# A change to a kernel

A Trainium2 kernel in raw Bass. Each change is traced through the code before it is run; then its result is given, and at the end why.

## The inputs

From the reference program:

~~~python
D_MODEL = 1024
BATCH = 1
SEQ = 256
DEPTH = 2
DEC_BATCH = 1
DEC_SEQ = 64
PAST_LEN = 512
CHUNK = 64
QBLOCK = 128
HEAD_DIM = 64
GROUP_WIDTH = D_MODEL // 4
N_GH = GROUP_WIDTH // HEAD_DIM
RMS_EPS = 1e-6
ROPE_THETA = 10000.0
LRU_WIDTH = GROUP_WIDTH
LRU_BLOCKS = N_GH
LRU_BLOCK = LRU_WIDTH // LRU_BLOCKS
CONV_W = 4
LRU_C = 8.0
MLA_HEADS = N_GH
MLA_Q_RANK = GROUP_WIDTH
MLA_KV_RANK = GROUP_WIDTH // 2
MLA_NOPE = HEAD_DIM
MLA_ROPE = HEAD_DIM // 2
MLA_V = HEAD_DIM
RET_HEADS = N_GH
RET_DK = HEAD_DIM
RET_DV = HEAD_DIM
MLSTM_HEADS = N_GH
MLSTM_DK = HEAD_DIM
MLSTM_DV = HEAD_DIM
FFN_HIDDEN = -(-8 * D_MODEL // (3 * 256)) * 256
IN_SIZES = (LRU_WIDTH, LRU_WIDTH,
            MLA_Q_RANK, MLA_KV_RANK, MLA_ROPE,
            RET_HEADS * RET_DK, RET_HEADS * RET_DK, RET_HEADS * RET_DV, RET_HEADS * RET_DV,
            MLSTM_HEADS * MLSTM_DK, MLSTM_HEADS * MLSTM_DK, MLSTM_HEADS * MLSTM_DV, MLSTM_HEADS * MLSTM_DV,
            2 * MLSTM_HEADS)
~~~

The reference program's inputs, by name, type and shape:

~~~text
x_prompt: float32 [1, 256, 1024]
x_sample: float32 [1, 64, 1024]
cache_mla_ckv: float32 [2, 1, 512, 128]
cache_mla_krope: float32 [2, 1, 512, 32]
state_lru_h: float32 [2, 1, 256]
state_lru_conv: float32 [2, 1, 3, 256]
state_ret: float32 [2, 1, 4, 64, 64]
state_mlstm_C: float32 [2, 1, 4, 64, 64]
state_mlstm_n: float32 [2, 1, 4, 64]
state_mlstm_m: float32 [2, 1, 4]
norm_mix: float32 [2, 1024]
w_in: float32 [2, 1024, 2984]
lru_conv_w: float32 [2, 4, 256]
lru_conv_b: float32 [2, 256]
lru_wa: float32 [2, 4, 64, 64]
lru_ba: float32 [2, 256]
lru_wx: float32 [2, 4, 64, 64]
lru_bx: float32 [2, 256]
lru_lambda: float32 [2, 256]
mla_q_norm: float32 [2, 256]
mla_wq_b: float32 [2, 256, 384]
mla_qn_norm: float32 [2, 64]
mla_qr_norm: float32 [2, 32]
mla_kv_norm: float32 [2, 128]
mla_kr_norm: float32 [2, 32]
mla_wkv_b: float32 [2, 128, 512]
mla_kn_norm: float32 [2, 64]
mlstm_b_if: float32 [2, 8]
out_norm: float32 [2, 1024]
w_out: float32 [2, 1024, 1024]
norm_ffn: float32 [2, 1024]
w_gu: float32 [2, 1024, 5632]
w_down: float32 [2, 2816, 1024]
~~~

## The kernel

This version passes the check below. Parts that the changes do not touch are left out, as marked.

~~~python
from contextlib import ExitStack
import numpy as np
import concourse.bass as bass
from concourse import mybir
ALU = mybir.AluOpType
ACT = mybir.ActivationFunctionType
AX = mybir.AxisListType
F32 = mybir.dt.float32
P = 128
D = 1024
KT = D // P
SEQ, DEC, PAST = 256, 64, 512
# ... lines 13 to 17 left out
H, HD = 4, 64
# ... lines 19 to 49 left out
def constants():
# ... lines 51 to 74 left out
    put("negmask", np.where(ok, 0.0, NEG))
# ... lines 76 to 159 left out
def build(nc, I, O):
    with ExitStack() as ctx:
# ... lines 162 to 164 left out
        def sem(name):
            if name not in sems:
                sems[name] = ctx.enter_context(nc.semaphore(name))
            return sems[name]
# ... lines 169 to 171 left out
        def C(name, rows=P):
            a, n = cat[name]
            return cst[0:rows, a:a + n]
        ident = C("ident")
# ... lines 176 to 232 left out
        r2b = [view(bstart + (1280 + h * T if h < 3 else 2560), T) for h in range(H)]
# ... lines 234 to 248 left out
        work = sb("work", [P, WORK])
# ... lines 250 to 264 left out
        dmx = part(512)
# ... lines 266 to 307 left out
        before = {}
# ... lines 309 to 336 left out
        def need(eng, name, l, n, k=None):
            assert per.setdefault(name, n) == n, name
            eng.wait_ge(sem(name), l * n + (n if k is None else k))
        def stepper(eng, chain):
            def step(ins, name=None, bank_read=None):
                if bank_read is not None:
                    use, l = bank_read
                    k = banks[use][0]
                    ins.then_inc(read[k], 1)
                    eng.wait_ge(read[k], l * nfill[k] + order[use])
                    return
                k = name or chain
                made[k] = made.get(k, 0) + 1
                ins.then_inc(sem(k), 1)
                eng.wait_ge(sem(k), made[k])
# ... lines 352 to 367 left out
        SMALL = []
# ... lines 369 to 386 left out
        GAINS, ROWLOADS, SMALL, CIN = SMALL[0], SMALL[1:], [], []
# ... lines 388 to 408 left out
        NTABLES = 16 * (len(SMALL[5::2]) + 1)
# ... lines 410 to 483 left out
        def _(pool):
# ... lines 485 to 489 left out
                if i < MSLOTS:
                    wait_filled(pool, "co3", l)
                else:
                    wait_used(pool, MIX_CHUNKS[i - MSLOTS], l)
                if i == 1:
                    need(pool, "h_sums", l, 4)
                wait_chunk(pool, name, l)
                a11, a12, a21, a22 = w[:, :, 0, 0, :], w[:, :, 1, 0, :], w[:, :, 0, 1, :], w[:, :, 1, 1, :]
                tt = nc.gpsimd.tensor_tensor
                step(tt(s3, a11, a21, ALU.subtract))
                step(tt(a21, a21, a22, ALU.add))
                step(tt(s2, a21, a11, ALU.subtract))
                step(tt(s4, a12, s2, ALU.subtract), "mixed")
            for n, t in enumerate((rows[:, :], cin[:, :, :, :, :], ct[:, :, :, :], wa[:, :, :, :], wx[:, :, :, :])):
                nc.gpsimd.memset(t, 0.0).then_inc(sem("cleared_small"), 1)
            nout = [0]
            def out(dst, src):
                nout[0] += 1
                pool.dma_start(dst, src, allow_slow_non_contiguous=True).then_inc(sem("out_done"), 16)
            def out_wait(mark):
                pool.wait_ge(sem("out_done"), 16 * mark)
            def load_latents(l):
                pool.dma_start(pckv[:, :, :], I["cache_mla_ckv"][l, 0].rearrange("(a p) c -> p a c", p=P)).then_inc(
                    sem("latents_loaded"), 16)
                pool.dma_start(wqb[:, :, :], I["mla_wq_b"][l].rearrange("(k p) n -> p k n", p=P)).then_inc(
                    sem("latents_loaded"), 16)
                pool.dma_start(wkvb[:, :], I["mla_wkv_b"][l]).then_inc(sem("latents_loaded"), 16)
            for l in range(DEPTH):
                if l == 0:
                    for n in range(2):
                        pool.wait_ge(sem("squared"), 2 * n + 2)
                        step(nc.gpsimd.tensor_tensor(hT[:, 2 * n, 0:T], hT[:, 2 * n, 0:T], hT[:, 2 * n + 1, 0:T], ALU.add),
                             "sq_pairs")
                    wait_chunk(pool, "ql", 0)
                    load_latents(0)
                    pool.wait_ge(sem("cleared_small"), 5)
                    for cdst, csrc in CIN:
                        pool.dma_start(cdst, csrc, allow_slow_non_contiguous=True).then_inc(sem("cin_loaded"), 16)
                    c1 = cat["negmask"][0]
                    pool.dma_start(cst[:, 2 * P:c1], I["consts"][:, 2 * P:c1]).then_inc(sem("consts_loaded"), 16)
                    for cdst, csrc in SMALL[0:4]:
                        pool.dma_start(cdst, csrc, allow_slow_non_contiguous=True).then_inc(sem("consts_loaded"), 16)
                    for cdst, csrc in SMALL[5::2]:
                        pool.dma_start(cdst, csrc, allow_slow_non_contiguous=True).then_inc(sem("tables_loaded"), 16)
                    pool.dma_start(cst[:, c1:], I["consts"][:, c1:]).then_inc(sem("tables_loaded"), 16)
                need(pool, "ckv_new", l, 1)
                out(O["p_ckv"][l, 0].rearrange("(t p) c -> p t c", p=P), ckvn[:, 0:2, :])
                out(O["s_ckv"][l, 0], ckvn[0:DEC, 2, :])
                need(pool, "krope_new", l, 1)
                out(O["p_krope"][l, 0].rearrange("(t p) c -> p t c", p=P), krr[:, 0:2, :])
                out(O["s_krope"][l, 0], krr[0:DEC, 2, :])
                need(pool, "m_rows", l, 1)
                pool.wait_ge(sem("tables_loaded"), NTABLES + 32 * l)
                for h in range(H):
                    arrived = sem("tables_loaded") if h < 2 else sem("latents_loaded")
                    pool.dma_start(r2b[h], r2[h:h + 1, :].unsqueeze(1).broadcast_to([1, P, T])).then_inc(arrived, 16)
                out(O["p_mm"][l].rearrange("b h -> h b"), mro[:, SEQ - 1:SEQ])
                out(O["s_mm"][l].rearrange("b h -> h b"), mro[:, T - 1:T])
                need(pool, "q_ready", l, 1)
                both, first = slice(QD, QD + 2), slice(QD, QD + 1)
                for x, n, masked, val in ((kT, KTILES * P, 64, NEG), (qT, TP, 0, 1.0)):
                    step(nc.gpsimd.memset(x[both, 0:n], 0.0))
                    step(nc.gpsimd.memset(x[both, P + masked:P + masked + 64], val))
                    step(nc.gpsimd.memset(x[first, P + masked:P + masked + 64], 0.0))
                    step(nc.gpsimd.memset(x[first, masked:masked + 64], val))
                pool.wait_ge(sem("out_done"), 16 * nout[0])
                now_made(pool, "b_out")
                def rotate(n):
                    p = n % 2
                    t2 = dmx[:, 0:T]
                    need(pool, "raw_c", l, 4, n + 1)
                    for q in range(4):
                        to, of = slice(32 * q, 32 * q + 32), slice(32 * (q ^ 1), 32 * (q ^ 1) + 32)
                        step(nc.gpsimd.tensor_copy(t2[to], raws[n][of]))
                    step(nc.gpsimd.tensor_tensor(t2, t2, C("sin_f"), ALU.mult))
                    step(nc.gpsimd.tensor_tensor(raws[n], raws[n], C("cos_f"), ALU.mult))
                    if n < 2:
                        for a in range(2):
                            rs = slice(a * HD, (a + 1) * HD)
                            step(nc.gpsimd.tensor_tensor(qh[rs, 2 * p + a, :], raws[n][rs], t2[rs], ALU.add),
# ... lines 570 to 575 stand in the diff
                            pool.wait_ge(sem("tables_loaded"), NTABLES)
                        need(pool, "decay_d", l, H)
                        wait_filled(pool, f"ds{H - 1}", l)
# ... lines 579 to 584 stand in the diff
                                out(O[pre + "_mC"][l, 0, h], sst[0:HD, h % 2, s, :])
                                out(O[pre + "_mn"][l, :, h, :], sst[HD:HD + 1, h % 2, s, :])
                            else:
                                out(O[pre + "_ret"][l, 0, h], sst[0:HD, h % 2, s, :])
                        pool.wait_ge(sem("out_done"), 16 * nout[0])
                        now_made(pool, "state_out")
                need(pool, "lru_x_in", l, 1)
                for s, (pre, e) in enumerate((("p", SEQ), ("s", 323))):
                    for k in range(2):
                        out(O[pre + "_lru_conv"][l, 0, :, k * P:(k + 1) * P].rearrange("j p -> p j"),
                            xpad[:, k, e:e + 3])
                need(pool, "lru_scanned", l, 1)
                for s, (pre, e) in enumerate((("p", SEQ - 1), ("s", AW - 1))):
                    for k in range(2):
                        out(O[pre + "_lru_h"][l, :, k * P:(k + 1) * P].rearrange("b p -> p b"),
                            ah[:, k, e:e + 1])
                pool.wait_ge(sem("out_done"), 16 * nout[0])
                now_made(pool, "a_out")
                if l + 1 < DEPTH:
                    wait_filled(pool, "kv2", l)
                    load_latents(l + 1)
                for i in range(MIXES):
                    mix_weights(l, i)
                if l + 1 < DEPTH:
                    wait_filled(pool, f"yc{NQ - 1}", l)
                    for t, val in ((qh[HD:P, 0::2, :], 0.0), (qh[0:HD, 1::2, :], 0.0), (kf[:, :, T:TP], 0.0),
                                   (wt[:, :, T:576], 0.0), (qg[:, :, DEC:P], 0.0), (vaug[:, :, :, HD:HD + 1], 1.0)):
                        step(nc.gpsimd.memset(t, val), "recleared")
            pool.wait_ge(sem("out_done"), 16 * nout[0])
        @block.tensor
        def _(pe):
            mm = nc.tensor.matmul
            def fill(ins, use):
                ins.then_inc(filled[banks[use][0]], 1)
            pe.wait_ge(sem("set_up"), 1)
            for _ in range(WARM):
                mm(ps[:, 7, 0:P], dmx[:, 0:P], dmx[:, 0:P], start=True, stop=True)
            pe.wait_ge(sem("x_cleared"), 1)
            def turn_x(ks):
                pe.wait_ge(sem(f"x_loaded{ks[0] // (KT // 2)}"), 64 if ks[0] == 0 else 48)
                for k in ks:
                    for t in range(NT):
                        ins = nc.tensor.transpose(ps[:, k, t * P:(t + 1) * P], xtm[:, t, k * P:(k + 1) * P], ident)
                    ins.then_inc(sem("pre_filled"), 1)
            turn_x(range(0, KT // 2))
            turn_x(range(KT // 2, KT))
            claim(pe, "ms1", 0)
            for n, k in enumerate((0, 2, 4, 5, 6, 7)):
                if n < 2:
                    pe.wait_ge(sem("sq_pairs"), n + 1)
                else:
                    need(pe, "squared", 0, 2 * KT, k + 1)
                ins = mm(bank("ms1", 0, T), C("ones"), hT[:, k, 0:T], start=(k == 0), stop=(k == KT - 1))
            fill(ins, "ms1")
            def norm_sum(use, l):
                claim(pe, use, l)
                for n, k in enumerate((0, KT - 2, KT - 1)):
                    if k >= KT - 2:
                        need(pe, "squared", l, 2 * KT, k + 1)
                    else:
                        pe.wait_ge(sem("sq_six"), l)
                    ins = mm(bank(use, 0, T), C("ones"), hT[:, k, 0:T], start=(n == 0), stop=(k == KT - 1))
                fill(ins, use)
            def feature(use, l, name, c, m, wait_h=False, ks=range(KT)):
                if ks[0] == 0:
                    claim(pe, use, l)
                    wait_chunk(pe, name, l)
                w = chunk(name, l, 256)
                for k in ks:
                    if wait_h:
                        need(pe, "normed", l, KT, k + 1)
                    ins = mm(bank(use, 0, T, m), w[:, k, c:c + m], hT[:, k, 0:T], start=(k == 0), stop=(k == KT - 1))
                if ks[-1] == KT - 1:
                    fill(ins, use)
            def value_tiles(which, l, p):
                u = f"{which}t{p}"
                claim(pe, u, l)
                need(pe, "v_raw", l, 4, (0 if which == "mv" else 2) + p + 1)
                if which == "rv":
                    need(pe, "wt_pad", l, 1)
# ... lines 665 to 706 left out
            def past_latents(l):
                claim(pe, "cpT", l)
                pe.wait_ge(sem("latents_loaded"), 48 + 80 * l)
# ... lines 710 to 712 left out
            for l in range(DEPTH):
# ... lines 714 to 776 left out
                for t in range(NT):
                    ins = mm(bank("qms", t, 1), qls[:, 0, t * P:(t + 1) * P], C("ones")[:, 0:1], start=True, stop=True)
# ... lines 779 to 787 left out
                if l == 0:
                    pe.wait_ge(sem("small_loaded"), 16 * len(SMALL[4::2]))
                    pe.wait_ge(sem("tables_loaded"), NTABLES)
# ... lines 791 to 807 left out
                mm(bank("gx", 0, H), C("ones", H), r3[:, DEC:DEC + H], start=True, stop=True)
                for p in range(2):
                    ins = mm(bank("gx", H + p * DEC, DEC), C("pairrow", H)[:, p * P:(p + 1) * P], r3[:, 0:DEC],
# ... lines 811 to 844 left out
                for h in range(H):
# ... lines 846 to 856 left out
                    head_out(f"do{h}", l, h, "w_d", HD + 1, ct[:, l, h, :], qg[:, h, :], True)
# ... lines 858 to 951 left out
                for t in range(2):
                    claim(pe, f"am{t}", l)
                    fill(mm(bank(f"am{t}", 0, AW), C("headmean"), an[:, t, :], start=True, stop=True), f"am{t}")
# ... lines 955 to 977 left out
                def first_units():
# ... lines 979 to 983 left out
                    def squares_sum(k, n):
                        need(pe, "squared", l, 2 * KT, KT + k + 1)
                        return mm(bank("ms2", 0, T), C("ones"), hT[:, k, 0:T], start=(n == 0), stop=(n == 1))
# ... lines 987 to 1105 left out
        def _(act):
# ... lines 1107 to 1143 left out
            for l in range(DEPTH):
# ... lines 1145 to 1153 left out
                        kv = bank(u, 0, 512).rearrange("p (h e) -> p h e", h=H)
                        step(A(vb[:, i, :, :], kv[:, :, HD:], ACT.Copy), "vb_ready")
                        if n0 + n > 0:
                            need(act, "k_ms", l, KTILES, n0 + n)
                        step(A(ksq[:, :, :], kv[:, :, 0:HD], ACT.Square), "k_squared")
                def latent_squares(p):
                    wait_filled(act, f"ql{p}", l)
                    step(A(qls[:, p, 0:T], bank(f"ql{p}", 0, T), ACT.Square), "qlat_sq")
                need(act, "arena_b", l, 1)
                if l > 0:
                    key_stats(PAST_TILES[0:2], 0)
                latent_squares(0)
                if l > 0:
                    key_stats(PAST_TILES[2:], 2)
                if l == 0:
                    past_copy(0)
                latent_squares(1)
                if l == 0:
                    key_stats(PAST_TILES, 0)
                need(act, "kvr_ms", l, 1)
                step(A(small[:, 0:NT], small[:, 8:8 + NT], ACT.Ln, scale=1.0 / KVR, bias=eps_c[:, :]))
                step(A(small[:, 3:3 + NT], small[:, 11:11 + NT], ACT.Ln, scale=1.0 / ROPE, bias=eps_c[:, :]))
                step(A(small[:, 0:6], small[:, 0:6], ACT.Exp, scale=-0.5), "kvr_rstd")
                if l == 0:
                    act.wait_ge(sem("cols_ready"), 2)
                need(act, "gif_abs", l, 1)
                step(A(lfr[:, :], lfr[:, :], ACT.Exp, scale=-1.0))
                step(A(lfr[:, :], lfr[:, :], ACT.Ln, bias=one_c[0:H, :]), "gif_ln")
                if l == 0:
                    act.wait_ge(sem("lam"), 1)
                    A(lamt[:, 1, :], lamt[:, 0, :], ACT.Exp, scale=-1.0).then_inc(sem("lam_exp"), 1)
                def value_raw(u, p):
                    wait_filled(act, u, l)
                    step(A(wt[:, p, 0:T], bank(u, 0, T), ACT.Copy), "v_raw")
                    now_read(act, u)
                def value_copy(which, grp, p):
                    u = f"{which}t{p}"
                    wait_filled(act, u, l)
                    step(A(vaug[:, :, 2 * p:2 * p + 2, 0:HD],
                           bank(u, 0, NT * P).rearrange("p (t h e) -> p t h e", t=NT, h=2), ACT.Copy), f"vaug_{grp}")
                    now_read(act, u)
                for p in range(2):
                    value_raw(f"mv{p}", p)
                wait_filled(act, "cnT", l)
                step(A(ckvT[:, 0:3 * P], bank("cnT", 0, 3 * P), ACT.Copy), "ckvT")
                now_read(act, "cnT")
                wait_filled(act, "qms", l)
                rsqrt_(l, small[:, 16:16 + NT], bank("qms", 0, NT), QR, name="qlat_rstd", use="qms")
                for p in range(2):
                    value_copy("mv", "d", p)
                need(act, "q_copied", l, 1)
                step(A(qsq[:, :, :, :].rearrange("p t h e -> p (t h e)"),
                       qtm[:, :, :, :].rearrange("p t h e -> p (t h e)"), ACT.Square), "q_squared")
                need(act, "q_ms", l, 1)
                step(A(small[:, 20:32], small[:, 44:56], ACT.Ln, scale=1.0 / HD, bias=eps_c[:, :]))
                step(A(small[:, 32:44], small[:, 56:68], ACT.Ln, scale=1.0 / ROPE, bias=eps_c[:, :]))
                step(A(small[:, 20:44], small[:, 20:44], ACT.Exp, scale=-0.5), "q_rstd")
                for p in range(2):
                    wait_filled(act, f"mk{p}", l)
                    step(A(kf[:, p, 0:T], bank(f"mk{p}", 0, T), ACT.Copy, scale=0.125), "mk_ready")
                    now_read(act, f"mk{p}")
                key_stats(range(3), KTILES - 3)
                need(act, "gate_arg", l, 2)
                sigmoid(gate[:, :, :].rearrange("p t n -> p (t n)"), one_c[:, :], "gate_d")
                need(act, "k_ms", l, KTILES)
                rsqrt_(l, small[:, 100:128], small[:, 72:100], HD, name="k_rstd")
                wait_filled(act, "rT", l)
                step(A(ctm[:, :, :].rearrange("p t h -> p (t h)"), bank("rT", 0, 12), ACT.Copy))
                step(A(em[:, :, :].rearrange("p t h -> p (t h)"), bank("rT", 12, 12), ACT.Exp), bank_read=("rT", l))
                wait_filled(act, "gx", l)
                step(A(glb[:, :], bank("gx", 0, H + 2 * DEC), ACT.Exp), "glb")
                now_read(act, "gx")
                wait_filled(act, "mkt", l)
                step(A(ktm[:, :, :].rearrange("p t n -> p (t n)"), bank("mkt", 0, NT * G), ACT.Copy), "ktm_d")
                now_read(act, "mkt")
                def raw_copy(n):
                    u = ("rq0", "rq1", "rk0", "rk1")[n]
                    wait_filled(act, u, l)
                    step(A(raws[n], bank(u, 0, T), ACT.Copy, scale=1.0 if n < 2 else 0.125), "raw_c")
                    now_read(act, u)
# ... lines 1234 to 1239 stand in the diff
                    step(A(d[:, 448:512], dmx[:, 448:512], ACT.Exp, bias=ctm[:, 2, h:h + 1]), "decay_d")
                    if h > 0:
                        raw_copy(h)
                def keys_copy(h):
                    wait_filled(act, f"bk{h}", l)
                    if h > 0:
                        wait_filled(act, f"bs{h - 1}", l)
                    step(A(kT[0:QD, :], bank(f"bk{h}", 0, KTILES * P, QD), ACT.Copy), "kT")
                    now_read(act, f"bk{h}")
                def exponentials(h):
                    need(act, "probs_max", l, H, h + 1)
                    if h > 0:
                        wait_filled(act, f"bp{h - 1}", l)
                    for n, (a, w_) in enumerate(((0, 128), (128, 256), (448, 576))):
                        ins = A(pr[:, a:a + w_], bank(f"bs{h}", a, w_), ACT.Exp,
                                bias=small[:, 128 + 3 * h + n:129 + 3 * h + n],
                                accum_out=small[:, 140 + 3 * h + n:141 + 3 * h + n])
                        step(ins, "probs" if n == 2 else None)
                    now_read(act, f"bs{h}")
                def probs_copy(h):
                    wait_filled(act, f"bp{h}", l)
                    if h > 0:
                        wait_filled(act, f"bo{h - 1}", l)
                    u = f"bp{h}"
                    step(A(pT[:, 0:384], bank(u, 0, 384), ACT.Copy))
                    step(A(pT[0:64, 384:512], bank(u, 384, 128, 64), ACT.Copy))
                    step(A(pT[:, 512:1024], bank(u, 512, 512), ACT.Copy), "pT")
                    now_read(act, u)
                def conv_input(k):
                    step(A(xpad[:, k, 259:262], cols[:, ROWS["conv0"] + l * 6 + k:ROWS["conv0"] + l * 6 + k + 5:2], ACT.Copy))
                    wait_filled(act, f"lx{k}", l)
                    step(A(xpad[:, k, 3:259], bank(f"lx{k}", 0, SEQ), ACT.Copy))
                    step(A(xpad[:, k, 262:326], bank(f"lx{k}", SEQ, DEC), ACT.Copy), "xpad")
                    now_read(act, f"lx{k}")
                def gelu_input(k):
                    wait_filled(act, f"lg{k}", l)
                    step(A(lg[:, k, 0:SEQ], bank(f"lg{k}", 0, SEQ), ACT.Copy))
                    step(A(lg[:, k, AS:AW], bank(f"lg{k}", SEQ, DEC), ACT.Copy), "lg")
                    now_read(act, f"lg{k}")
                keys_copy(0)
                wait_filled(act, f"do{H - 1}", l)
                value_raw("rv0", 0)
                keys_copy(1)
                exponentials(0)
                need(act, "yms_d", l, 1)
                rsqrt_(l, yst[:, 1, :], yst[:, 0, :], HD, name="yrstd_d")
                value_raw("rv1", 1)
                probs_copy(0)
                exponentials(1)
                keys_copy(2)
                value_copy("rv", "c", 0)
                conv_input(0)
                probs_copy(1)
                value_copy("rv", "c", 1)
                exponentials(2)
                keys_copy(3)
                conv_input(1)
                probs_copy(2)
                exponentials(3)
                probs_copy(3)
                need(act, "ri_arg", l, 4)
                sigmoid(ri[:, :, :, :].rearrange("p g k n -> p (g k n)"), one_c[:, :], "ri")
                wait_filled(act, "rkt", l)
                step(A(ktm[:, :, :].rearrange("p t n -> p (t n)"), bank("rkt", 0, NT * G), ACT.Copy), "ktm_c")
                now_read(act, "rkt")
                need(act, "yms_b", l, 1)
                rsqrt_(l, yst[:, 4, :], yst[:, 3, :], HD, name="yrstd_b")
                fl = lambda x: x[:, :, :].rearrange("p k n -> p (k n)")
                need(act, "ay", l, 1)
                step(A(fl(aw), fl(ay), ACT.Exp), "aw")
                step(A(fl(an), fl(aw), ACT.Ln), "an")
                need(act, "rg_arg", l, 2)
                sigmoid(raw[:, 0:2, :].rearrange("p k n -> p (k n)"), one_c[:, :], "rg_sig")
                gelu_input(0)
                if l == 0:
                    act.wait_ge(sem("lam"), 2)
                for t in range(2):
                    step(A(aa[:, t, :], ri[:, 0, t, :], ACT.Exp, scale=c8[:, 2 * l + t:2 * l + t + 1]))
                need(act, "ln_args", l, 1)
                step(A(fl(ln3), fl(ln3), ACT.Ln), "ln_done")
# ... lines 1320 to 1369 left out
        def _(dve):
            step = stepper(dve, "dve_chain")
            v = nc.vector
            step(v.memset(dmx[:, 0:P], 0.0), "set_up")
# ... lines 1374 to 1390 left out
            def rope_t(x, out, heads):
                c2 = C("cos_t").rearrange("p (t n) -> p t n", t=NT)
                sn = C("sin_t").rearrange("p (t n) -> p t n", t=NT)
# ... lines 1394 to 1400 left out
            def group_tail(l, grp, y, stat):
# ... lines 1402 to 1404 left out
                step(v.tensor_reduce(yst[:, stat, :], ysq[:, :, :, :].rearrange("p t h e -> p (t h) e"), AX.X, ALU.add),
                     f"yms_{grp}")
            def group_tail2(l, grp, y, stat):
                need(dve, f"yrstd_{grp}", l, 1)
                yv = y[:, :, :, :].rearrange("p t h e -> p (t h) e")
                step(v.tensor_tensor(yv, yv, yst[:, stat + 1, :].unsqueeze(2).broadcast_to([P, NT * H, HD]), ALU.mult),
                     f"y_{grp}")
# ... lines 1412 to 1449 left out
            for l in range(DEPTH):
# ... lines 1451 to 1499 left out
                                     bcn[:, l, 0:KVR].unsqueeze(1).broadcast_to([P, NT, KVR]), ALU.mult), "ckv_new")
                for p in range(2):
                    wait_filled(dve, f"mo{p}", l)
                    step(v.tensor_scalar(gate[:, p, :], bank(f"mo{p}", 0, T), SIG_MIN, None, ALU.max), "gate_arg")
                    now_read(dve, f"mo{p}")
                wait_filled(dve, "mig", l)
                step(v.tensor_scalar(gif[:, :], bank("mig", 0, T, H), col("b_i", l, H), None, ALU.add), bank_read=("mig", l))
                wait_filled(dve, "mfg", l)
                step(v.tensor_scalar(gff[:, :], bank("mfg", 0, T, H), col("b_f", l, H), None, ALU.add), bank_read=("mfg", l))
                step(v.scalar_tensor_tensor(out=lfr[:, :], in0=gff[:, :], scalar=-1.0, in1=gff[:, :],
                                            op0=ALU.mult, op1=ALU.max), "gif_abs")
                step(v.tensor_tensor(krn[:, :, :], krn[:, :, :],
                                     small[:, 3:6].unsqueeze(2).broadcast_to([P, NT, ROPE]), ALU.mult))
                step(v.tensor_tensor(krn[:, :, :], krn[:, :, :],
                                     bcn[:, l, KVR:KVR + ROPE].unsqueeze(1).broadcast_to([P, NT, ROPE]), ALU.mult))
                c2, sn, lo, hi = rope_t(None, None, False)
                rt = sc[:, :, 0:32]
                step(v.tensor_tensor(lo(rt), hi(krn[:, :, :]), sn, ALU.mult))
                step(v.tensor_tensor(hi(rt), lo(krn[:, :, :]), sn, ALU.mult))
                step(v.tensor_tensor(krr[:, :, :], krn[:, :, :], c2, ALU.mult))
                step(v.tensor_tensor(lo(krr[:, :, :]), lo(krr[:, :, :]), lo(rt), ALU.subtract))
                step(v.tensor_tensor(hi(krr[:, :, :]), hi(krr[:, :, :]), hi(rt), ALU.add), "krope_new")
                if l == 0:
                    state_tables()
                    lam_tables()
                need(dve, "gif_ln", l, 1)
                step(v.scalar_tensor_tensor(out=lfr[:, :], in0=gff[:, :], scalar=0.0, in1=lfr[:, :],
                                            op0=ALU.min, op1=ALU.subtract))
                need(dve, "qlat_rstd", l, 1)
                for t in range(NT):
                    wait_filled(dve, f"qt{t}", l)
                    step(v.tensor_scalar(qtm[:, t, :, :].rearrange("p h e -> p (h e)"), bank(f"qt{t}", 0, H * QD),
                                         small[:, 16 + t:17 + t], None, ALU.mult), bank_read=(f"qt{t}", l))
                now_made(dve, "q_copied")
                one = C("ones", H)[:, 0:1]
                for a, e, init in ((0, SEQ, 0.0), (SEQ, T, m0[:, l:l + 1])):
                    step(v.tensor_tensor_scan(bro[:, a:e], C("ones", H)[:, 0:1].broadcast_to([H, e - a]), lfr[:, a:e],
                                              0.0, ALU.mult, ALU.add))
                    step(v.tensor_tensor_scan(mro[:, a:e], lfr[:, a:e], gif[:, a:e], init, ALU.add, ALU.max))
                step(v.tensor_tensor(r1[:, 0:T], gif[:, :], bro[:, :], ALU.subtract))
                step(v.tensor_tensor(r2[:, :], bro[:, :], mro[:, :], ALU.subtract))
                step(v.tensor_scalar(r3[:, 0:DEC], r2[:, SEQ:T], m0[:, l:l + 1], None, ALU.add))
                step(v.tensor_scalar(r3[:, DEC:DEC + H], ident[0:H, 0:H], r3[:, DEC - 1:DEC], None, ALU.mult))
                step(v.tensor_scalar(nm[:, 0:T], mro[:, :], -1.0, None, ALU.mult), "m_rows")
                need(dve, "q_squared", l, 1)
                q12 = qtm[:, :, :, :].rearrange("p t h e -> p (t h) e")
                s12 = qsq[:, :, :, :].rearrange("p t h e -> p (t h) e")
                step(v.tensor_reduce(small[:, 44:56], s12[:, :, 0:HD], AX.X, ALU.add))
                step(v.tensor_reduce(small[:, 56:68], s12[:, :, HD:], AX.X, ALU.add), "q_ms")
                for p in range(2):
                    wait_filled(dve, f"mq{p}", l)
                    for a in range(2):
                        rs = slice(a * HD, (a + 1) * HD)
                        ins = v.tensor_copy(qh[rs, 2 * p + a, :], ps[rs, banks[f"mq{p}"][0], 0:T])
                        step(ins, "mq_ready" if a else None)
                    now_read(dve, f"mq{p}")
                need(dve, "q_rstd", l, 1)
                step(v.tensor_tensor(q12[:, :, 0:HD], q12[:, :, 0:HD],
                                     small[:, 20:32].unsqueeze(2).broadcast_to([P, 12, HD]), ALU.mult))
                step(v.tensor_tensor(q12[:, :, HD:], q12[:, :, HD:],
                                     small[:, 32:44].unsqueeze(2).broadcast_to([P, 12, ROPE]), ALU.mult))
                step(v.tensor_tensor(q12[:, :, HD:], q12[:, :, HD:],
                                     bcn[:, l, KVR + ROPE:].unsqueeze(1).broadcast_to([P, 12, ROPE]), ALU.mult))
                c2, sn, lo, hi = rope_t(None, None, True)
                x, tmp = qtm[:, :, :, HD:], qsq[:, :, :, 0:32]
                step(v.tensor_tensor(lo(tmp), hi(x), sn, ALU.mult))
                step(v.tensor_tensor(hi(tmp), lo(x), sn, ALU.mult))
                step(v.tensor_tensor(x, x, c2, ALU.mult))
                step(v.tensor_tensor(lo(x), lo(x), lo(tmp), ALU.subtract))
                step(v.tensor_tensor(hi(x), hi(x), hi(tmp), ALU.add), "q_ready")
                key_copies(range(3), KTILES - 3)
                if l == 0:
                    dve.wait_ge(sem("small_loaded"), 16 * len(SMALL[4::2]))
                    dve.wait_ge(sem("tables_loaded"), NTABLES)
                need(dve, "glb", l, 1)
                for p in range(2):
                    step(v.tensor_tensor(qg[:, 2 * p:2 * p + 2, 0:DEC], qh[:, 2 * p:2 * p + 2, SEQ:T],
                                         glb[:, H + p * DEC:H + (p + 1) * DEC].unsqueeze(1).broadcast_to([P, 2, DEC]),
                                         ALU.mult), "qg_d" if p else None)
                wait_bank_read(dve, "rT", l)
# ... lines 1580 to 1593 stand in the diff
                def d_values(h):
                    u = f"do{h}"
                    wait_filled(dve, u, l)
                    o = bank(u, 0, 195).rearrange("p (t e) -> p t e", t=NT)
                    rr = yst[:, 2, 0:3]
                    step(v.scalar_tensor_tensor(out=rr, in0=o[:, :, HD], scalar=-1.0, in1=em[:, :, h],
                                                op0=ALU.mult, op1=ALU.max))
                    step(v.tensor_tensor(rr, rr, o[:, :, HD], ALU.max))
                    step(v.reciprocal(rr, rr))
                    step(v.tensor_tensor(ytm[:, :, h, :], o[:, :, 0:HD], rr.unsqueeze(2).broadcast_to([P, NT, HD]), ALU.mult))
                def d_state(h):
                    u = f"do{h}"
                    gstate = l * 2 * H + h
                    if gstate >= 2:
                        dve.wait_ge(sem("state_out"), gstate - 1)
                    step(v.tensor_copy(sst[:, h % 2, 0, :], bank(u, 200, 64, HD + 1)))
                    step(v.scalar_tensor_tensor(out=sst[:, h % 2, 1, :], in0=csn[:, l, h, :], scalar=glb[0:HD + 1, h:h + 1],
# ... lines 1611 to 1617 stand in the diff
                        step(v.tensor_copy(kb[:, i, :, HD:], src.unsqueeze(1).broadcast_to([P, H, ROPE])))
                    need(dve, "k_rstd", l, 1)
                    k28 = kb[:, :, :, :].rearrange("p k h e -> p (k h) e")
                    step(v.tensor_tensor(k28[:, :, 0:HD], k28[:, :, 0:HD],
                                         small[:, 100:128].unsqueeze(2).broadcast_to([P, 28, HD]), ALU.mult), "kb_ready")
                for h in range(H):
                    need(dve, "decay_d", l, H, h + 1)
                    wait_filled(dve, f"ds{h}", l)
                    for a, n in SCORE_PARTS:
# ... lines 1627 to 1634 stand in the diff
                        d_out(h - 1)
                d_values(H - 1)
                step(v.memset(wt[:, :, T:TP], 0.0), "wt_pad")
                def carry_c():
                    need(dve, "rq_ready", l, 2)
                    cr = C("cross").rearrange("p (k n) -> p k n", k=2)
                    for p in range(2):
                        step(v.tensor_tensor(qg[:, 2 * p:2 * p + 2, 0:DEC], qh[:, 2 * p:2 * p + 2, SEQ:T],
                                             cr[:, p, :].unsqueeze(1).broadcast_to([P, 2, DEC]), ALU.mult),
                             "qg_c" if p else None)
                def queries(h):
                    wait_filled(dve, f"bq{h}", l)
                    if h > 0:
                        wait_filled(dve, f"bs{h - 1}", l)
                    step(v.tensor_scalar(qT[0:QD, :], bank(f"bq{h}", 0, TP, QD), gq[0:QD, l:l + 1], None, ALU.mult), "qT")
                    now_read(dve, f"bq{h}")
                def maxima(h):
                    wait_filled(dve, f"bs{h}", l)
                    for n, (a, w_) in enumerate(((0, 128), (128, 256), (448, 576))):
                        step(v.tensor_reduce(small[:, 128 + 3 * h + n:129 + 3 * h + n], bank(f"bs{h}", a, w_), AX.X, ALU.max,
                                             negate=True), "probs_max" if n == 2 else None)
                def b_out(h):
                    need(dve, "probs", l, H, h + 1)
                    rs3 = small[:, 152 + 3 * h:155 + 3 * h]
                    step(v.reciprocal(rs3, small[:, 140 + 3 * h:143 + 3 * h]))
                    wait_filled(dve, f"bo{h}", l)
                    step(v.tensor_tensor(ybm[:, 0:2, h, :], bank(f"bo{h}", 0, 128).rearrange("p (t e) -> p t e", t=2),
                                         rs3[:, 0:2].unsqueeze(2).broadcast_to([P, 2, HD]), ALU.mult))
                    step(v.tensor_scalar(ybm[0:DEC, 2, h, :], bank(f"bo{h}", 128, 64, DEC), rs3[0:DEC, 2:3], None, ALU.mult),
                         bank_read=(f"bo{h}", l))
                def gate_arg(p):
                    wait_filled(dve, f"rg{p}", l)
                    step(v.tensor_scalar(raw[:, p, :], bank(f"rg{p}", 0, T), SIG_MIN, None, ALU.max), "rg_arg")
                    step(v.tensor_copy(gate[:, p, :], bank(f"rg{p}", 0, T)))
                    now_read(dve, f"rg{p}")
                def convolve(k):
                    step(v.memset(xpad[:, k, 0:3], 0.0))
                    need(dve, "xpad", l, 2, k + 1)
                    wj = lambda j: col("conv_w", l * 8 + j * 2 + k)
                    step(v.tensor_scalar(xc[:, k, :], xpad[:, k, 0:AW], wj(0), col("conv_b", 2 * l + k), ALU.mult, ALU.add))
                    for j in range(1, CONV):
                        step(v.scalar_tensor_tensor(out=xc[:, k, :], in0=xpad[:, k, j:j + AW], scalar=wj(j), in1=xc[:, k, :],
                                                    op0=ALU.mult, op1=ALU.add), "conv_done" if (k == 1 and j == 3) else None)
                def gates_in(t):
                    for g_, u in enumerate((f"ga{t}", f"gx{t}_")):
                        wait_filled(dve, u, l)
                        step(v.tensor_scalar(ri[:, g_, t, :], bank(u, 0, AW), col(("ba", "bx")[g_], 2 * l + t), SIG_MIN,
                                             ALU.add, ALU.max), "ri_arg")
                        now_read(dve, u)
                queries(0)
                d_state(H - 1)
                maxima(0)
                queries(1)
                group_tail(l, "d", ytm, 0)
                group_tail2(l, "d", ytm, 0)
                maxima(1)
                need(dve, "gate_d", l, 1)
                group_out(l, "dT", 6, True)
                b_out(0)
                queries(2)
                maxima(2)
                b_out(1)
                queries(3)
                convolve(0)
                maxima(3)
                b_out(2)
                convolve(1)
                now_made(dve, "lru_x_in")
                carry_c()
                gate_arg(0)
                gates_in(0)
                gates_in(1)
                gate_arg(1)
                need(dve, "ri", l, 1)
                for t in range(2):
                    step(v.tensor_scalar(ay[:, t, :], ri[:, 0, t, :], c16[:, 2 * l + t:2 * l + t + 1], -41.5, ALU.mult, ALU.max),
                         "ay" if t else None)
                b_out(3)
                group_tail(l, "b", ybm, 3)
                dec = C("decay").rearrange("p (h n) -> p h n", h=H)
# ... lines 1715 to 1911 left out
~~~

## The check

Each version is built for the chip and then run in the instruction-level simulator with its race detector on. The run must end, and the outputs must be finite and agree with the reference within bounds. A version can fail by a data race, a semaphore race, a deadlock, NaN or inf, wrong values, a read of memory that it has not written, or a refusal by the build. The simulator fills memory that was never written with NaN and refuses most reads of bytes that still belong to an earlier tile.

## Change 1, to the kernel above

~~~diff
--- before.py
+++ after.py
@@ -570,6 +570,18 @@
                                  "rq_ready" if a else None)
                     else:
                         step(nc.gpsimd.tensor_tensor(kf[:, p, 0:T], raws[n], t2, ALU.add), "rk_ready")
+                def decay_arg(h):
+                    if h < 2:
+                        pool.wait_ge(sem("tables_loaded"), NTABLES + 32 * (l + 1))
+                    else:
+                        pool.wait_ge(sem("latents_loaded"), 80 * (l + 1))
+                    if h > 0:
+                        need(pool, "decay_d", l, H, h)
+                    for a, q0, n in ((0, 0, 256), (256, 128, 128), (448, 256, 64)):
+                        step(nc.gpsimd.tensor_tensor(dmx[:, a:a + n], r2b[h][:, q0:q0 + n], C("negmask")[:, a:a + n],
+                                                     ALU.add), "dmx" if a == 448 else None)
+                decay_arg(0)
+                decay_arg(1)
                 for grp in "dc":
                     if grp == "c":
                         if l == 0:
@@ -579,6 +591,8 @@
                         for n in range(4):
                             rotate(n)
                     for h in range(H):
+                        if grp == "d" and h + 2 < H:
+                            decay_arg(h + 2)
                         need(pool, f"state_{grp}", l, H, h + 1)
                         for s, pre in ((0, "p"), (1, "s")):
                             if grp == "d":
@@ -1234,6 +1248,8 @@
                 raw_copy(0)
                 for h in range(H):
                     need(act, "dmx", l, H, h + 1)
+                    if h >= 2:
+                        need(act, "w_d", l, H, h - 1)
                     d = dh[:, h % 2, :]
                     step(A(d[:, 0:256], dmx[:, 0:256], ACT.Exp, bias=ctm[:, 0, h:h + 1]))
                     step(A(d[:, 256:384], dmx[:, 256:384], ACT.Exp, bias=ctm[:, 1, h:h + 1]))
@@ -1580,14 +1596,6 @@
                 def tails(h, src, e):
                     end = src[:, 255::128].unsqueeze(2).broadcast_to([P, NT, e])
                     return v.tensor_tensor(vw[:, h % 2, :, 0:e], vaug[:, :, h, 0:e], end, ALU.mult)
-                def decay_arg(h):
-                    if h < 2:
-                        dve.wait_ge(sem("tables_loaded"), NTABLES + 32 * (l + 1))
-                    else:
-                        dve.wait_ge(sem("latents_loaded"), 80 * (l + 1))
-                    for a, q0, n in ((0, 0, 256), (256, 128, 128), (448, 256, 64)):
-                        step(v.tensor_tensor(dmx[:, a:a + n], r2b[h][:, q0:q0 + n], C("negmask")[:, a:a + n], ALU.add),
-                             "dmx" if a == 448 else None)
                 def d_out(h):
                     d_values(h)
                     d_state(h)
@@ -1611,7 +1619,6 @@
                                                 in1=bank(u, 264, 64, HD + 1), op0=ALU.mult, op1=ALU.add), "state_d")
                     now_read(dve, u)
                 need(dve, "vaug_d", l, 2)
-                decay_arg(0)
                 def key_rows():
                     for i in range(KTILES):
                         src = krr[:, i, :] if i < 3 else pkr[:, l, i - 3, :]
@@ -1627,8 +1634,6 @@
                         step(v.tensor_tensor(wt[:, h % 2, a:a + n], bank(f"ds{h}", a, n), dh[:, h % 2, a:a + n], ALU.mult))
                     now_read(dve, f"ds{h}")
                     step(tails(h, dh[:, h % 2, :], HD + 1), "w_d")
-                    if h + 1 < H:
-                        decay_arg(h + 1)
                     if h == 0:
                         key_rows()
                     if h > 0:
~~~

### Trace

1. Hunks in order.
 - Pool, before `for grp in "dc"`: new `decay_arg(h)` reads `r2b[h]` and `negmask`, writes `dmx`, waits on `tables_loaded`, `latents_loaded` and `decay_d`, and increments `dmx`. Heads 0 and 1 are called at once.
 - Pool, `d` loop: `decay_arg(h + 2)` for h = 0, 1, ahead of the `state_d` wait.
 - ACT: from h = 2, a wait on `w_d` with k = h - 1 before `dh[:, h % 2, :]` is written.
 - DVE: the old `decay_arg` goes, with its DMA waits.
 - DVE: the call for head 0 after `vaug_d` goes.
 - DVE: the call for h + 1 after `w_d` goes.

2. Operands. `tensor_tensor(dmx[:, a:a + n], r2b[h][...], C("negmask")[...], ALU.add)` has SBUF operands on the same 128 partitions. `dmx` is cut from `work`; `r2b` is a DMA destination; `negmask` is in `cst`. The Trainium skill bars GpSimd from PSUM, and each core serves its own 16 partitions here. Widths are 256, 128 and 64 into columns 0, 256 and 448, the ranges ACT reads. Legal.

3. Do the inputs arrive first? `c1 = cat["negmask"][0]` begins the constants piece loaded under `tables_loaded`, counted in NTABLES. `r2b[0]` and `r2b[1]` add 32 a layer to that semaphore; heads 2 and 3 add 32 to `latents_loaded`, beside 48 from `load_latents`.
 - Layer 0: NTABLES + 32 and 80. Layer 1: NTABLES + 64 and 160.
 - `load_latents(l + 1)` is issued by Pool after the whole `d` loop, so no later increment fills the count early. The sums are full totals, as the Trainium skill requires for several DMAs on one semaphore. Closed.

4. Can `dmx` be overwritten while ACT reads it? Head h > 0 waits `need(pool, "decay_d", l, H, h)`. In layer 0, heads 1, 2, 3 wait for 1, 2, 3; in layer 1 for 5, 6, 7. The named ACT step is the third exponential, and the two before it are waited on by their chain, so the count means all three reads have ended.
 - Head 0 of layer 1 has no such wait. Pool earlier executed `need(pool, "decay_d", l, H)` for layer 0 and stepped through each `rotate`, whose `t2` is also `dmx`. Own accesses are therefore complete.
 - Head 0 of layer 0 follows the DVE `memset` and the warm-up matmul reads. Pool has already waited for `m_rows` and `q_ready`, which rest on projections from later PE work. Closed.

5. Do the Pool writes to `dmx` follow one another safely? Each piece passes through `step`, which waits for its own increment. The third carries `dmx`; no other printed step uses that name, so head h makes the total l * 4 + h + 1, the amount ACT's `need(act, "dmx", l, H, h + 1)` expects. The shared `made` dictionary keeps one count under one issuing engine.

6. Does `dh` lose its protection? Formerly `dmx` for head h + 1 followed `w_d` for head h on DVE. Now Pool may be ahead.
 - ACT h = 2 waits `w_d` at 1 in layer 0, or 5 in layer 1: the DVE reads of head 0's slot are done, since the `wt` products and `tails` are stepped before that increment.
 - h = 3 waits 2 or 6, freeing slot 1.
 - h = 0 and 1 in layer 1 reuse slots from layer 0. They follow Pool's `dmx`, which follows `need(pool, "m_rows", l, 1)`; DVE makes layer 1's `m_rows` after its layer 0 instructions, each waited on. There are H steps of `w_d` a layer, matching the `per` argument. Closed.

7. Can the three engines wait in a circle? First trip:
 - Pool makes `dmx` 1; ACT makes `decay_d` 1; Pool makes `dmx` 2, while DVE uses head 0 and makes `w_d` 1.
 - ACT makes `decay_d` 2. Pool, at h = 0, makes `dmx` 3 before it waits for `state_d` 1. DVE at h = 1 makes `w_d` 2 and runs `d_out(0)`, giving `state_d` 1.
 - ACT at h = 2 has `w_d` 1 and `dmx` 3, so `decay_d` 3 follows. Pool finishes state 0, then at h = 1 makes `dmx` 4 before waiting for `state_d` 2. ACT at h = 3 has `w_d` 2.
 - DVE at h = 3 gets `decay_d` 4, then `d_state(2)` waits `state_out` 1, already made by Pool before `dmx` 4. In layer 1, `d_state(0)` waits 7, a layer 0 total; `d_state(2)` waits 9, made after Pool's h = 0.
 - `raw_copy(1)` to `raw_copy(3)` keep their place on ACT. PE's bank order for those uses is left out; the new ACT wait is weaker than the former DVE order at the same head, which put `w_d` h before head h. No circle appears.

8. Does Pool reach head 0 in time? Before it stand `q_ready`, the `kT`/`qT` memsets and an `out_done` wait. `q_ready` is made by DVE before its decay loop; the outputs drained came from `ckv_new`, `krope_new` and `m_rows`, also earlier. Nothing there needs `decay_d` of this layer.

9. Did removed DVE waits guard another DVE access? DVE rewrites `r2` in the next layer, while the `r2b` DMAs read it. DVE's `need(dve, "decay_d", l, H, h + 1)` now rests on ACT, on Pool's `dmx`, and on Pool's DMA waits, so all four reads are covered before the next layer. For the later `decay` constants, DVE still waits `tables_loaded` at NTABLES. `wait_bank_read(dve, "rT", l)` remains for `em`.

10. Can DVE overwrite `r2b[1]` while Pool still reads it? `key_rows` at h = 0 may run beside Pool's head 1. It writes `kb[..., HD:]` and scales `kb[..., 0:HD]`. The scaling presumes `kb` already filled, with key copies made around the `r2b` loads, which argues against overlap, but the layout lines are left out. `d_out(0)` writes `ytm`, `yst` and `sst` beside Pool's head 2 reads; their placement is also unprinted. The `kT` and `qT` memsets precede the reads in Pool order, as before.

11. Does the earlier write to `dmx` meet another tenant of `work`? Head 0 no longer waits for DVE to pass `glb` and `vaug_d`, so ACT's `ksq` writes can be concurrent. Whether `part` ever reuses columns is not printed; the visible use of `dmx` outside decay is `rotate` and the start-up. Likewise `raw_copy(2)` may now overtake `key_rows`; `raws` is not seen to share `krr`, `pkr` or `kb`. No printed overlap supports a fault.

12. Are the other two-slot buffers still held? `wt[:, h % 2]` and `vw[:, h % 2]` are written by DVE at h = 2 only after `d_out(0)` at h = 1 waited for `do0`. That closes the PE reads of head 0, independently of where `decay_arg` runs.

13. The riskiest new access is ACT's early overwrite of `dh[:, h % 2, :]`; `need(act, "w_d", l, H, h - 1)` closes it. Reuse of `dmx` is closed by the Pool wait on `decay_d`. The remaining doubt is unseen aliasing of `r2b`, `raws` or `dmx`, which would show as a data race. The printed order supports a forecast that the version passes.

Verdict before the run: it passes the check (chance of passing: 80 in 100).

### Result

The version passed the check. It also gave the right result on a Trainium2 chip.

## Why change 1 passed

A near version failed with a data race:

~~~text
RaceCondition: Single-core race (core 0)
WRITE(work) without proper synchronization with prior op READ(work) which is DVE instruction #129, but this WRITE is only synchronized with DVE instructions through #126.
Prior Instruction I-7343 : DVE TensorTensor wait:S[filled2]>=4 out=[dt.float32@work_set+7052:[[10770, 128], [1, 384]]] in=[dt.float32@ps_set+1024:[[4096, 128], [1, 384]], dt.float32@work_set+6028:[[10770, 128], [1, 384]]] op=AluOpType.mult  update:S[dve_chain]++1
[cut]
~~~

From that version to this one:

~~~diff
--- before.py
+++ after.py
@@ -1249,4 +1249,6 @@
                 for h in range(H):
                     need(act, "dmx", l, H, h + 1)
+                    if h >= 2:
+                        need(act, "w_d", l, H, h - 1)
                     d = dh[:, h % 2, :]
                     step(A(d[:, 0:256], dmx[:, 0:256], ACT.Exp, bias=ctm[:, 0, h:h + 1]))
~~~

The easiest place to break was ACT's reuse of the two `dh` slots. Before the change, DVE itself made `dmx` for head h + 1 after head h's `w_d`. ACT therefore could not start head 2 until DVE had finished reading `dh` for heads 0 and 1.

Beside its DMA waits, Pool's `decay_arg` for head 2 waits only for `decay_d`, which says that ACT has read `dmx`. It says nothing of DVE's reads of `dh`. `need(act, "w_d", l, H, h - 1)` restores that edge: head 2 waits for 1 in layer 0 and 5 in layer 1, and head 3 for 2 and 6. DVE steps through the score products and `tails` before that count arrives, so the slot is free.

The near version differs only by lacking that wait. Its message names DVE #129, a `TensorTensor` multiply of a PSUM operand by a `work` operand over 384 columns. That fits the product of `bank(f"ds{h}", a, n)` and `dh[:, h % 2, a:a + n]`. The unsafe write is ordered only through DVE #126. The writer is cut; it is likely ACT's exponential into the same slot. The rule, a write needs an ordering edge after the earlier read, comes from the message.

The trace in hindsight. The forecast was right. Step 6 decided it: it found the lost `dh` ordering and recounted the waits as 1 and 5, then 2 and 6. Step 13 named the same line. One clause is false: step 10 says that the `kT` and `qT` memsets precede the `r2b` reads in Pool order "as before", but before the change those reads were on DVE, so that order is new. It does not touch the verdict.

Steps 10 and 11 left the placement of `r2b`, `raws` and `dmx` open because the layout is left out; the pass shows that the checker found no race there. Step 7 left PE's bank order open, and the run's end settles that it does not deadlock. Step 12 rested on the unprinted `head_out` for PE's reads of `wt` and `vw`; the pass agrees with it. The chip result was right in its own run.

To carry over. When a producer moves from the engine that also consumed a later buffer to another engine, check which slot reuse the old program order protected, and look for a wait on that consumer's completion before the slot is rewritten.
